# A change to a kernel

A Trainium2 kernel in raw Bass. Each change is traced through the code before it is run; then its result is given, and at the end why.

## The inputs

From the reference program:

~~~python
D_MODEL = 1024
BATCH = 1
SEQ = 128
DEPTH = 1
DEC_BATCH = 1
DEC_SEQ = 512
PAST_LEN = 128
GRID_W = 64
MIX_W = D_MODEL
LRU_W = MIX_W // 2
LRU_BLOCKS = 8
LRU_BS = LRU_W // LRU_BLOCKS
LRU_CONV = 4
LRU_PAD_L = 2
LRU_PAD_R = 1
RGLRU_C = 8.0
GLA_W = MIX_W - LRU_W
GLA_HEADS = 4
GLA_DV = GLA_W // GLA_HEADS
GLA_DK = GLA_DV // 2
GLA_QK = GLA_HEADS * GLA_DK
GLA_RANK = 16
GLA_TAU = 16.0
GLA_CHUNK = 64
N_GROUPS = 4
EXP_PER_GROUP = 4
N_EXPERTS = N_GROUPS * EXP_PER_GROUP
TOP_K_IN_GROUP = 2
D_EXPERT = 256
EPS = 1e-6
IN_SIZES = (LRU_W, LRU_W, GLA_QK, GLA_QK, GLA_W, GLA_W, 2 * GLA_RANK)
IN_SPLITS = tuple(int(s) for s in np.cumsum(IN_SIZES)[:-1])
IN_COLS = int(sum(IN_SIZES))
kernel_name = "hybrid_lru_gla_hmoe_diffusion_step"
~~~

The reference program's inputs, by name, type and shape:

~~~text
x_prompt: float32 [1, 128, 1024]
x_sample: float32 [1, 512, 1024]
state_lru: float32 [1, 1, 2, 512]
state_gla: float32 [1, 1, 2, 4, 64, 128]
c: float32 [1, 1024]
c_ctx: float32 [1024]
ada_w: float32 [1, 1024, 6144]
ada_b: float32 [1, 6144]
norm1_g: float32 [1, 1024]
w_in: float32 [1, 1024, 2592]
conv_w: float32 [1, 4, 512]
conv_b: float32 [1, 512]
lru_wr: float32 [1, 2, 8, 64, 64]
lru_br: float32 [1, 2, 512]
lru_wi: float32 [1, 2, 8, 64, 64]
lru_bi: float32 [1, 2, 512]
lru_lam: float32 [1, 2, 512]
gla_wg: float32 [1, 2, 16, 256]
gla_bg: float32 [1, 2, 256]
gla_norm_g: float32 [1, 128]
w_out: float32 [1, 1024, 1024]
norm2_g: float32 [1, 1024]
router_gw: float32 [1, 1024, 4]
router_gb: float32 [1, 4]
router_ew: float32 [1, 1024, 16]
router_eb: float32 [1, 16]
exp_w13: float32 [1, 16, 1024, 512]
exp_w2: float32 [1, 16, 256, 1024]
final_g: float32 [1024]
~~~

## The kernel

This version passes the check below. Parts that the changes do not touch are left out, as marked.

~~~python
from contextlib import ExitStack
import concourse.bass as bass
from concourse import mybir
F32 = mybir.dt.float32
I32 = mybir.dt.int32
U32 = mybir.dt.uint32
ALU = mybir.AluOpType
ACT = mybir.ActivationFunctionType
AX = mybir.AxisListType
P = 128
EPS = 1e-6
GRID_W = 64
CHUNK = 64
RGLRU_C = 8.0
GLA_TAU = 16.0
def hybrid_step(nc, x_prompt, x_sample, state_lru, state_gla, c, c_ctx, ada_w, ada_b, norm1_g, w_in,
# ... lines 17 to 19 left out
    D = x_sample.shape[2]
    NS = x_sample.shape[1]
    NP = x_prompt.shape[1]
    N = NS + NP
    KD = D // P
    NT = N // P
    ST = NS // P
    LW = lru_br.shape[2]
    LC = LW // P
    LB = lru_wr.shape[3]
    HEADS, DK, DV = state_gla.shape[3:]
# ... lines 31 to 34 left out
    SC = NS // CHUNK
    NG = router_gw.shape[2]
    NE = router_ew.shape[2]
# ... lines 38 to 45 stand in the diff
    assert (D, N, LC, QT, DV, NE, DC, NT) == (1024, 640, 4, 2, P, 16, 2, 5)
# ... lines 47 to 52 left out
    with ctx:
        def sb(name, shape, dt=F32):
            return ctx.enter_context(nc.sbuf_tensor(name, shape, dt))
        def sem(name):
            return ctx.enter_context(nc.semaphore(name))
        W_WORDS = KD * 512
# ... lines 59 to 65 left out
        TMPW = 12 * N + LC * XLP + LC * N + XLP + 16 * P
# ... lines 67 to 100 left out
        rows = [[tmp[:, 0:D], tmp[:, D:2 * D], tmp[:, 4 * N:4 * N + D], tmp[:, 4 * N + D:4 * N + 2 * D]],
# ... lines 102 to 106 left out
        e13 = [r1[:, 0:W_WORDS], wring[:, 1, :], wring[:, 2, :], tmp[:, o0:o0 + W_WORDS]]
        e13 = [w.rearrange("p (k f) -> p k f", k=KD) for w in e13]
        mix_flat = mixT[:, :, :].rearrange("p k n -> p (k n)")
        e2 = [vtok[:, 0:DC * D], wring[:, 0, 0:DC * D], wring[:, 0, DC * D:2 * DC * D], mix_flat[:, 0:DC * D]]
        e2 = [w.rearrange("p (k f) -> p k f", k=DC) for w in e2]
        junk = r1[:, :].rearrange("p (t d) -> p t d", t=NT)
        gx = mix_flat[:, DC * D:DC * D + 3 * D].rearrange("p (b d) -> p b d", b=3)
        xgT = tmp[:, 0:2 * D].rearrange("p (b k n) -> p b k n", b=2, k=KD)
        xr = xres[:, 0:3, :]
        ob = xres[:, 3:5, :]
# ... lines 117 to 123 stand in the diff
        NSM = 89
# ... lines 125 to 140 left out
        ones = sb("ones", [P, P])
        before = sb("before", [P, P])
# ... lines 143 to 149 left out
        dec = sb("dec", [P, 4, NC])
# ... lines 151 to 157 stand in the diff
            spaces[space][0] += a * b
            return tmp[:, lo:lo + a * b].rearrange("p (a b) -> p a b", a=a)
        sel_a = scratch_of(2 * NT, P, "mid").rearrange("p (i t) n -> p i t n", i=2)
# ... lines 161 to 165 left out
        at8 = scratch_of(2, 8).bitcast(U32)
        le8 = scratch_of(1, 8)[:, 0, :]
        r4 = scratch_of(5, NT * NG).rearrange("p a (t e) -> p a t e", t=NT)
# ... lines 169 to 178 stand in the diff
        ov_sel_a = tmp[:, 14 * N:14 * N + 2 * NT * P].rearrange("p (n q) -> p n q", n=2 * NT)
        ov_sel_b = tmp[:, 14 * N + 2 * NT * P:14 * N + 2 * NT * (P + 2 * NOV)].rearrange("p (n q) -> p n q", n=2 * NT)
        rt3 = scratch_of(4, 2 * NT)
        rt = sb("rt", [P, 8, NT])
# ... lines 183 to 199 stand in the diff
        ps = ctx.enter_context(nc.psum_tensor("ps", [P, 3, 1024], F32))
        ms = ctx.enter_context(nc.psum_tensor("ms", [P, 2, 512], F32))
# ... lines 202 to 323 left out
        back_out = [sem(f"back_out{i}") for i in range(3)]
        z_half = sem("z_half")
        z_sum = sem("z_sum")
        z_root = sem("z_root")
        normed = sem("normed")
        rows_done = [sem(f"rows_done{i}") for i in range(2)]
# ... lines 330 to 341 left out
        tables = sem("tables")
# ... lines 343 to 348 stand in the diff
        x_turned = sem("x_turned")
        first_turned = sem("first_turned")
        first_taken = sem("first_taken")
        x_taken = sem("x_taken")
        hid = sem("hid")
# ... lines 354 to 357 left out
        y_done = sem("y_done")
# ... lines 359 to 385 left out
        def wait_taken(eng, name):
            who, n = count(name)
            eng.wait_ge(took[who], n)
# ... lines 389 to 397 left out
        def _(sp):
# ... lines 399 to 472 left out
            for kind in range(4):
# ... lines 474 to 510 stand in the diff
                with sp.Fori(0, NOV) as i:
                    with sp.If(n_over > i):
                        e = sp.value_load(eidi[0:1, bass.ds(i, 1)], min_val=0, max_val=NE - 1)
                        sp.dma_start(e13[0], exp_w13[0, bass.ds(e, 1)].rearrange("a (k p) f -> p (a k) f", p=P)).then_inc(ov["w"], 16)
                        sp.dma_start(e2[0], exp_w2[0, bass.ds(e, 1)].rearrange("a (k p) f -> p (a k) f", p=P)).then_inc(ov["w"], 16)
# ... lines 516 to 520 left out
        def _(pool):
            n_chain = [0]
            def link(ins):
                n_chain[0] += 1
                ins.then_inc(pool_chain, 1)
                pool.wait_ge(pool_chain, n_chain[0])
# ... lines 527 to 529 left out
            nc.gpsimd.affine_select(out=ident[:, :], in_=ident[:, :], compare_op=ALU.not_equal, fill=1.0, base=0,
                                    pattern=[[-1, P]], channel_multiplier=1).then_inc(consts, 1)
# ... lines 532 to 540 left out
            nc.gpsimd.affine_select(out=before[:, :], in_=ones[:, :], compare_op=ALU.is_gt, fill=0.0, base=0,
                                    pattern=[[1, P]], channel_multiplier=-1)
            nc.gpsimd.affine_select(out=mask[:, 0, :], in_=ones[:, :], compare_op=ALU.is_ge, fill=0.0, base=0,
                                    pattern=[[1, P]], channel_multiplier=-1)
            link(nc.gpsimd.affine_select(out=mask[:, 1, :], in_=ones[:, :], compare_op=ALU.is_ge, fill=0.0, base=0,
                                         pattern=[[-1, P]], channel_multiplier=1))
# ... lines 547 to 553 stand in the diff
            link(nc.gpsimd.memset(gd[:, :], 1.0))
# ... lines 555 to 566 left out
            def rows_at(col):
# ... lines 568 to 603 stand in the diff
            gather(0)
            gather(1)
            gather(2)
# ... lines 607 to 626 stand in the diff
                all_landed()
# ... lines 628 to 648 left out
        def _(act):
            A = nc.scalar.activation
            n_chain = [0]
            def chain(ins):
                n_chain[0] += 1
                ins.then_inc(act_chain, 1)
# ... lines 655 to 879 left out
            def silu_of(u):
# ... lines 881 to 883 left out
                A(sact[:, u % 2, :], ms[:, u % 2, 0:DE], ACT.Silu).then_inc(silu, 1)
            act.wait_ge(x_turned, 1)
            A(xgT[:, 0, KD // 2:, :].rearrange("p k n -> p (k n)"), ps[:, 0, 512:D], ACT.Copy).then_inc(x_taken, 1)
            silu_of(0)
            def row_roots(u):
                for h in range(2):
                    act.wait_ge(z_half, 2 * u + h + 1)
# ... lines 891 to 904 stand in the diff
            with act.If(n_over > 0):
                with act.Fori(0, NOV) as i:
                    with act.If(n_over > i):
                        act.wait_ge(ov["hid"], i + 1)
                        A(sact[:, 0, :], ms[:, 0, 0:DE], ACT.Silu).then_inc(ov["silu"], 1)
# ... lines 910 to 917 left out
        def _(pe):
            mm = nc.tensor.matmul
# ... lines 920 to 1185 left out
            for t in range(NT):
                wait_taken(pe, f"oT{t}")
                start(f"mx{t}")
                mix(t, 0, range(0, 4))
# ... lines 1190 to 1195 stand in the diff
                if t == 0:
# ... lines 1197 to 1199 left out
                if t:
                    pe.wait_ge(router_ready, 1)
# ... lines 1202 to 1207 stand in the diff
                    turn_rows(t, 0)
# ... lines 1209 to 1212 left out
            table(NT - 2)
# ... lines 1214 to 1227 stand in the diff
                if u:
                    pe.wait_ge(x_taken, u)
                for k in range(KD):
                    i = nc.tensor.transpose(ps[:, 0, k * P:(k + 1) * P], gx[:, u % 3, k * P:(k + 1) * P], ident[:, :])
                    if u == 0 and k == KD // 2 - 1:
                        i.then_inc(first_turned, 1)
                i.then_inc(x_turned, 1)
            def hidden(u, ks):
                b = u % 2
                if u == 0:
# ... lines 1238 to 1250 stand in the diff
                b = u % 2
# ... lines 1252 to 1256 left out
                i.then_inc(a_turned, 1)
# ... lines 1258 to 1281 stand in the diff
            n_over = pe.value_load(eidi[0:1, NOV:NOV + 1], min_val=0, max_val=NOV)
# ... lines 1283 to 1312 left out
        def _(dve):
            V = nc.vector
            tt_, ts_, stt = V.tensor_tensor, V.tensor_scalar, V.scalar_tensor_tensor
            n_chain = [0]
            def chain(ins):
                n_chain[0] += 1
                ins.then_inc(dve_chain, 1)
            def settle():
                dve.wait_ge(dve_chain, n_chain[0])
            def link(ins):
                chain(ins)
                settle()
# ... lines 1325 to 1337 left out
                V.tensor_reduce(dst, src, AX.X, ALU.add).then_inc(took["D"], 1)
# ... lines 1339 to 1359 left out
                V.tensor_copy(hT[:, k, :], ready(f"xT{k}")[:, 0:N]).then_inc(took["D"], 1)
# ... lines 1361 to 1620 left out
            def by_group(ap):
                return ap.rearrange("p (g e) -> p g e", g=NG)
            def choose(t):
# ... lines 1624 to 1637 left out
                link(V.tensor_reduce(le8[:, 0:EG], oh_scr[:, 0, t, :].rearrange("p (g e) -> p e g", g=NG), AX.X, ALU.add))
# ... lines 1639 to 1656 stand in the diff
                link(tt_(oh_scr[:, :, t, :], r16[:, 0:2, t, :], rk, ALU.mult))
                mine = rank.rearrange("p (i t) -> p t i", i=2)[:, t, :]
                link(V.tensor_reduce(mine, oh_scr[:, :, t, :], AX.X, ALU.add))
                tt_(sel_a[:, :, t, :], numbers[:, :].rearrange("p (a n) -> p a n", a=1).to_broadcast([P, 2, P]),
                    mine.rearrange("p (i a) -> p i a", a=1).to_broadcast([P, 2, P]), ALU.is_equal).then_inc(placed, 1)
            def gather_table(t):
                dve.wait_ge(tables, t + 1)
                if t:
# ... lines 1665 to 1670 stand in the diff
                scaled_rows(t, 0)
                if t >= 2:
                    gather_table(t - 2)
                if t == 0:
                    dve.wait_ge(shift_sums, 1)
                    link(tt_(cb[:, :, :], ms[:, 1, 0:2 * (NG + NE)].rearrange("p (s n) -> p s n", s=2),
                             rbias[:, :].rearrange("p (a e) -> p a e", a=1).to_broadcast([P, 2, NG + NE]), ALU.add))
# ... lines 1678 to 1683 stand in the diff
            gather_table(NT - 2)
            choose(NT - 1)
# ... lines 1686 to 1699 stand in the diff
            link(ts_(rt[:, 2, :], rt[:, 0, :], 1.0, None, ALU.add))
            link(tt_(rt[:, 2, :], rt[:, 2, :], rt[:, 5, :], ALU.mult))
            link(V.reciprocal(rt[:, 6, :], rt[:, 2, :]))
# ... lines 1703 to 1709 stand in the diff
                step(ts_(scr, code, float(FIN), -float(FAR), ALU.is_ge, ALU.mult))
                step(stt(out_row[:, 0, units], code, float(FAR - FIN), scr, ALU.add, ALU.add))
# ... lines 1712 to 1745 stand in the diff
                    link(V.tensor_reduce(eidf[:, 0:NOV], eid_c[:, :, :], AX.X, ALU.add))
# ... lines 1747 to 1749 left out
            def take_x(u):
                dve.wait_ge(x_turned, u + 1)
                if u >= 2:
                    dve.wait_ge(hid, u - 1)
                V.tensor_copy(xgT[:, u % 2, :, :].rearrange("p k n -> p (k n)"), ps[:, 0, :]).then_inc(x_taken, 1)
            def activate(u):
                b = u % 2
# ... lines 1757 to 1763 stand in the diff
                dve.wait_ge(a_turned, u + 1)
# ... lines 1765 to 1776 stand in the diff
            def add_rows(u):
                for h in range(2):
                    cols = slice(512 * h, 512 * h + 512)
                    dve.wait_ge(y_done, 2 * u + h + 1)
                    tt_(g2[:, cols], ps[:, 2, cols], g2[:, cols], ALU.mult).then_inc(y_taken, 1)
                    dve.wait_ge(y_taken, 2 * u + h + 1)
                    if h == 0:
# ... lines 1784 to 1811 stand in the diff
                def each(col, n):
                    return col.rearrange("p (c a) -> p c a", a=1).to_broadcast([P, 2 * NT, n])
# ... lines 1814 to 1820 stand in the diff
                dve.wait_ge(ov["made"], 3)
                tt_(rt3[:, 3, :].rearrange("p (i t) -> p i t", i=2), rt3[:, 3, :].rearrange("p (i t) -> p i t", i=2),
                    tokid[:, :].rearrange("p (a t) -> p a t", a=1).to_broadcast([P, 2, NT]), ALU.add).then_inc(ov["made"], 1)
                dve.wait_ge(ov["made"], 4)
                tt_(ov_sel_b[:, :, 0:NOV], ov_sel_b[:, :, NOV:2 * NOV], each(rt3[:, 3, :], NOV), ALU.mult).then_inc(ov["made"], 1)
# ... lines 1826 to 1837 left out
                step(ts_(coded[:, 1, units], coded[:, 0, units], float(FIN), -float(FIN), ALU.is_ge, ALU.mult))
# ... lines 1839 to 1845 stand in the diff
                        V.tensor_copy(ov_num[:, 1:2], prompt[:, bass.ds(i + NE, 1)])
# ... lines 1847 to 1849 left out
                        V.tensor_copy(ov_idx[:, 0:1], slot_tok[:, bass.ds(i + NE, 1)]).then_inc(ov["tok"], 1)
                        dve.wait_ge(ov["tok"], i + 1)
                        stt(g2, rows[1][3], ov_num[:, 1:2], rows[0][3], ALU.mult, ALU.add).then_inc(ov["g2"], 1)
                        dve.wait_ge(ov["xT"], i + 1)
                        V.tensor_copy(xgT[:, 0, :, :].rearrange("p k n -> p (k n)"), ps[:, 0, :]).then_inc(ov["xg"], 1)
# ... lines 1855 to 1893 left out
~~~

## The check

Each version is built for the chip and then run in the instruction-level simulator with its race detector on. The run must end, and the outputs must be finite and agree with the reference within bounds. A version can fail by a data race, a semaphore race, a deadlock, NaN or inf, wrong values, a read of memory that it has not written, or a refusal by the build. The simulator fills memory that was never written with NaN and refuses most reads of bytes that still belong to an earlier tile. The race detector takes semaphore waits and drains, with what follows from them, as order. Queue order serves between TensorE's matmuls and transposes, except in the row-tile case below; on another engine it does not order a compute instruction's write after an earlier compute instruction's read, whatever the distance. It also counts as data races, when nothing orders them, two engines on one PSUM bank and 32-partition quadrant, reads included; two matmuls from different row tiles of one tiling mode into one bank and quadrant; and two Pool instructions in which different Q7 cores both read or both write the same 16 partitions, the cores being counted from each operand's start partition. A wait on an engine's compute instruction covers its earlier compute instructions. Most reads of SBUF or PSUM bytes last written under another tensor's name are refused, padding included.

## Change 1, to the kernel above

~~~diff
--- before.py
+++ after.py
@@ -38,8 +38,10 @@
     EG = NE // NG
     DE = exp_w2.shape[2]
     DC = DE // P
-    NOV = 2 * N // P - 1
+    CAP = P - 32
+    NOV = 2 * N // (CAP + 1)
     NU = NE + NOV
+    NW = EG
     PAD = GRID_W + 3
     PADS = NS // GRID_W * PAD
     XLP = PADS + NP + 3
@@ -117,7 +119,16 @@
         g2 = tmp[:, 10 * N:10 * N + D]
         sq = tmp[:, 10 * N + D:10 * N + 2 * D]
         fing = tmp[:, 4 * N:4 * N + D]
-        order_of = [EG * g + j for j in range(EG) for g in range(NG)]
+        shared_col = {0: 3, 2: 2 * NG, 3: 3 * NG + 1}
+        block_cols = [0, 1, 2, 4, 5, 6, 7, 9, 10, 11, 14, 15, 12]
+        load_cols = [0, 3, 1, 2, 4, 5, 6, 7, 9, 8, 10, 11, 14, 13, 15, 12]
+        load_slot = [0, 1, 2, 3, 0, 2, 1, 3, 0, 2, 1, 3, 0, 1, 2, 3]
+        freed_by = [None] * 4 + [0, 1, 2, 2, 3, 4, 5, 6, 7, 8, 9, 9]
+        NB = len(block_cols)
+        W1 = 3
+        def block_loads(u):
+            own, wave = block_cols[u], block_cols[u] // NG
+            return load_cols.index(own), load_cols.index(shared_col[wave]) if wave in shared_col else None
         sact = tmp[:, 10 * N + 2 * D:10 * N + 2 * D + 2 * DE].rearrange("p (b f) -> p b f", b=2)
         act_sb = vtok[:, DC * D:DC * D + 2 * DE].rearrange("p (b f) -> p b f", b=2)
         aT = gd[:, 0:2 * DE].rearrange("p (b k n) -> p b k n", b=2, k=DC)
@@ -151,7 +162,7 @@
         st = sb("st", [P, 4, NT])
         rw = sb("rw", [P, KD, NG + NE])
         rbias = sb("rbias", [P, NG + NE])
-        spaces = {"mid": [4 * N + 2 * D, 10 * N], "end": [14 * N + 5 * D, TMPW]}
+        spaces = {"mid": [4 * N + 2 * D, 10 * N], "end": [14 * N + 5 * D, TMPW], "low": [2 * D + 64, 4 * N]}
         def scratch_of(a, b, space="end"):
             lo, hi = spaces[space]
             assert lo + a * b <= hi
@@ -169,10 +180,11 @@
         r16 = scratch_of(3, NT * NE).rearrange("p a (t e) -> p a t e", t=NT)
         csum = scratch_of(NT, NE)
         tok_sel = scratch_of(2, NT * NE)
-        th_scr = csum.rearrange("p a b -> p (a b)")[:, 0:NE * (NT - 1)].rearrange("p (a b) -> p a b", a=NE)
-        eid_c = tok_sel.rearrange("p a b -> p (a b)")[:, 0:NOV * NE].rearrange("p (a b) -> p a b", a=NOV)
+        th_scr = csum.rearrange("p a b -> p (a b)")[:, 0:NE * NT].rearrange("p (a b) -> p a b", a=NE)
         tok_sel = tok_sel.rearrange("p a (t e) -> p a t e", t=NT)
-        gate_sel = scratch_of(2, NT * 2 * NE).rearrange("p a (t h e) -> p a t h e", t=NT, h=2)
+        gate_sel = scratch_of(2, NT * 2 * NE)
+        eid_c = gate_sel.rearrange("p a b -> p (a b)")[:, 0:NOV * NE].rearrange("p (a b) -> p a b", a=NOV)
+        gate_sel = gate_sel.rearrange("p a (t h e) -> p a t h e", t=NT, h=2)
         oh_scr = scratch_of(2, NT * NE).rearrange("p a (t e) -> p a t e", t=NT)
         rt2 = scratch_of(6, 2 * NT)
         tok_sum = scratch_of(1, NE)[:, 0, :]
@@ -183,17 +195,29 @@
         xb = rt[:, :, :].rearrange("p a t -> p (a t)")[:, 0:2 * LC].rearrange("p (c s) -> p c s", c=LC)
         numbers = sb("numbers", [P, P])
         tokid = sb("tokid", [P, NT])
-        thresholds = sb("thresholds", [P, NT - 1])
+        thresholds = sb("thresholds", [P, NT])
         cnt = sb("cnt", [P, 6, NE])
         eidf = sb("eidf", [P, NOV + 1])
         eidi = sb("eidi", [P, NOV + 1], I32)
         slot_tok = sb("slot_tok", [P, NU], I32)
-        slot_gate = sb("slot_gate", [P, NU])
+        ordi = sb("ordi", [P, NE], I32)
         FIN, FAR = 1024, 4096
-        coded = scratch_of(2, NU)
-        prompt = scratch_of(1, NU)[:, 0, :]
+        coded = scratch_of(2, NU, "low")
+        prompt = scratch_of(1, NU, "low")[:, 0, :]
+        gate_last = scratch_of(2, NU, "low")
+        slot_gate, slot_last = gate_last[:, 0, :], gate_last[:, 1, :]
         back_row = sb("back_row", [P, NU], I32)
-        out_row = scratch_of(2, NU).bitcast(I32)
+        out_row = scratch_of(2, NU, "low").bitcast(I32)
+        load_key = scratch_of(1, NE, "low")[:, 0, :]
+        key_end = scratch_of(1, NG, "low")[:, 0, :]
+        in_wave = scratch_of(NW, NE, "low")
+        wave_of = scratch_of(1, NE, "low")[:, 0, :]
+        cap_of = scratch_of(1, NE, "low")[:, 0, :]
+        ordf = scratch_of(1, NE, "low")[:, 0, :]
+        tok_table = scratch_of(1, NE, "low")[:, 0, :]
+        tok_rows = scratch_of(1, NE, "low")[:, 0, :]
+        wave_scr = scratch_of(NW, NE, "low")
+        gate_scr = scratch_of(2, NW * NE).rearrange("p h (w e) -> p h w e", w=NW)
         un = scratch_of(5, NE, "mid")
         ov_idx = sb("ov_idx", [P, 4], I32)
         ov_num = sb("ov_num", [P, 2])
@@ -343,6 +367,9 @@
         gates_placed = sem("gates_placed")
         gate_table = sem("gate_table")
         routed = sem("routed")
+        summed = sem("summed")
+        counted = sem("counted")
+        ordered = sem("ordered")
         e13_in = [sem(f"e13_in{i}") for i in range(4)]
         e2_in = [sem(f"e2_in{i}") for i in range(4)]
         gx_in = [sem(f"gx_in{i}") for i in range(3)]
@@ -474,37 +501,50 @@
                 load_row(1, kind)
             sp.wait_ge(lfin_t_out, 1)
             sp.dma_start(state_lru_new[0, 0].rearrange("s (c n) -> (s c) n", n=P), lfin_t[:, :]).then_inc(outs, 16)
-            def load13(u):
-                w = exp_w13[0, order_of[u]].rearrange("(k p) f -> p k f", p=P)
-                sp.dma_start(e13[u % 4], w).then_inc(e13_in[u % 4], 16)
-            def load2(u):
-                w = exp_w2[0, order_of[u]].rearrange("(k p) f -> p k f", p=P)
-                sp.dma_start(e2[u % 4], w).then_inc(e2_in[u % 4], 16)
-            load13(0)
-            load2(0)
-            load13(1)
+            def expert_of(n):
+                c = load_cols[n]
+                return sp.value_load(ordi[0:1, c:c + 1], min_val=0, max_val=NE - 1)
+            def load13(n, e):
+                w = exp_w13[0, bass.ds(e, 1)].rearrange("a (k p) f -> p (a k) f", p=P)
+                sp.dma_start(e13[load_slot[n]], w).then_inc(e13_in[load_slot[n]], 16)
+            def load2(n, e):
+                w = exp_w2[0, bass.ds(e, 1)].rearrange("a (k p) f -> p (a k) f", p=P)
+                sp.dma_start(e2[load_slot[n]], w).then_inc(e2_in[load_slot[n]], 16)
             for t in range(NT):
+                if t == 1:
+                    sp.wait_ge(ordered, 1)
+                    first = [expert_of(n) for n in range(4)]
+                    load13(0, first[0])
+                    load2(0, first[0])
+                    load13(1, first[1])
+                if t == NT - 1:
+                    wait_taken(sp, "mx4")
+                    load13(2, first[2])
                 sp.wait_ge(h2_ready, t + 1)
                 sp.dma_start(h2_d[t * P:(t + 1) * P, :], h2[:, t % 2, :]).then_inc(h2_out[t % 2], 16)
                 sp.wait_ge(x1_half, 2 * t + 2)
                 sp.dma_start(xacc_d[t * P:(t + 1) * P, :], xres[:, t, :]).then_inc(x1_out, 16)
-            wait_taken(sp, "mx4")
+            load2(1, first[1])
             sp.wait_ge(gx_in[0], 16)
-            load2(1)
-            load13(2)
-            load2(2)
+            load2(2, first[2])
             sp.wait_ge(logits_ready, NT)
             for i in range(2):
                 sp.wait_ge(h2_out[i], 16 * ((NT - i + 1) // 2))
-            load13(3)
-            load2(3)
+            load13(3, first[3])
+            load2(3, first[3])
             sp.wait_ge(h2_ready, NT)
             sp.dma_start(fing, final_g.rearrange("(a n) -> a n", a=1).to_broadcast([P, D])).then_inc(fg_in, 16)
-            for u in range(4, NE):
-                sp.wait_ge(hid, u - 3)
-                load13(u)
-                sp.wait_ge(y_done, 2 * (u - 3))
-                load2(u)
+            sp.wait_ge(ordered, 2)
+            before_it = None
+            for n in range(4, NE + 1):
+                if n < NE:
+                    e = expert_of(n)
+                    sp.wait_ge(hid, freed_by[n] + 1)
+                    load13(n, e)
+                if n > 4:
+                    sp.wait_ge(y_done, 2 * (freed_by[n - 1] + 1))
+                    load2(n - 1, before_it)
+                before_it = e
             sp.wait_ge(moe_done, 1)
             n_over = sp.value_load(eidi[0:1, NOV:NOV + 1], min_val=0, max_val=NOV)
             with sp.If(n_over > 0):
@@ -547,7 +587,8 @@
             link(nc.gpsimd.memset(mask[0:CHUNK, 0, CHUNK:P], 0.0))
             link(nc.gpsimd.memset(mask[CHUNK:P, 1, 0:CHUNK], 0.0))
             nc.gpsimd.iota(numbers[:, :], pattern=[[1, P]], base=0, channel_multiplier=0, allow_small_or_imprecise_dtypes=True)
-            nc.gpsimd.iota(thresholds[:, :], pattern=[[P, NT - 1]], base=P, channel_multiplier=0, allow_small_or_imprecise_dtypes=True)
+            nc.gpsimd.iota(thresholds[:, :], pattern=[[P, NT]], base=0, channel_multiplier=0, allow_small_or_imprecise_dtypes=True)
+            nc.gpsimd.memset(slot_tok[:, :], 0)
             nc.gpsimd.iota(tokid[:, :], pattern=[[P, NT]], base=-N, channel_multiplier=1, allow_small_or_imprecise_dtypes=True) \
                 .then_inc(consts, 1)
             wait_taken(pool, "g3")
@@ -568,36 +609,38 @@
                 return bass.IndirectOffsetOnAxis(ap=col.bitcast(U32), axis=0)
             def gather(u):
                 b = u % 3
-                e = order_of[u]
+                e = block_cols[u]
                 if u >= 3:
                     pool.wait_ge(x_turned, u - 2)
                 pool.indirect_dma_start(gx[:, b, :], None, h2_d[:, :], rows_at(slot_tok[:, e:e + 1]),
                                         bounds_check=N - 1, oob_is_err=False).then_inc(gx_in[b], 16)
             def gather_residual(u):
-                e = order_of[u]
+                e = block_cols[u]
                 if u >= 3:
                     pool.wait_ge(back_out[u % 3], 16 * (u // 3))
-                if u >= 3 + NG:
-                    pool.wait_ge(normed, u - 3 - NG + 1)
+                if u in (10, 11):
+                    pool.wait_ge(back_out[(u - 2) % 3], 16 * ((u - 2) // 3 + 1))
+                if u >= 3 + W1:
+                    pool.wait_ge(normed, u - 3 - W1 + 1)
                 pool.indirect_dma_start(xr[:, u % 3, :], None, xacc_d[:, :], rows_at(slot_tok[:, e:e + 1]),
                                         bounds_check=N - 1, oob_is_err=False).then_inc(xr_in[u % 3], 16)
             def put_back(u):
-                e = order_of[u]
+                e = block_cols[u]
                 pool.wait_ge(z_half, 2 * u + 2)
                 pool.indirect_dma_start(xacc_d[:, :], rows_at(back_row[:, e:e + 1]), xr[:, u % 3, :], None,
                                         bounds_check=N - 1, oob_is_err=False).then_inc(back_out[u % 3], 16)
             def give_out(u):
-                e = order_of[u]
-                pool.wait_ge(normed, u - NG + 1)
+                e = block_cols[u]
+                pool.wait_ge(normed, u - W1 + 1)
                 pool.indirect_dma_start(y_sample[0], rows_at(out_row[:, 0, e:e + 1]), ob[:, u % 2, :], None,
                                         bounds_check=NS - 1, oob_is_err=False).then_inc(rows_done[u % 2], 16)
                 pool.indirect_dma_start(y_prompt[0], rows_at(out_row[:, 1, e:e + 1]), ob[:, u % 2, :], None,
                                         bounds_check=NP - 1, oob_is_err=False).then_inc(rows_done[u % 2], 16)
             def all_landed():
                 for i in range(3):
-                    pool.wait_ge(back_out[i], 16 * ((NE - i + 2) // 3))
+                    pool.wait_ge(back_out[i], 16 * ((NB - i + 2) // 3))
                 for i in range(2):
-                    pool.wait_ge(rows_done[i], 32 * (NE - NG) // 2)
+                    pool.wait_ge(rows_done[i], 32 * (NB - W1) // 2)
             pool.wait_ge(routed, 1)
             for i in range(2):
                 pool.wait_ge(h2_out[i], 16 * ((NT - i + 1) // 2))
@@ -607,20 +650,21 @@
             pool.wait_ge(x1_out, 16 * NT)
             gather_residual(0)
             gather_residual(1)
+            pool.wait_ge(routed, 2)
             gather(3)
-            for u in range(NE):
-                if u + 4 < NE:
+            for u in range(NB):
+                if u + 4 < NB:
                     gather(u + 4)
-                if u > NG:
+                if u > W1:
                     give_out(u - 1)
                 if u == 0:
                     pool.wait_ge(decoded, 1)
-                if u + 1 < NE:
+                if u + 1 < NB:
                     put_back(u)
-                if u + 2 < NE:
+                if u + 2 < NB:
                     gather_residual(u + 2)
-            give_out(NE - 1)
-            put_back(NE - 1)
+            give_out(NB - 1)
+            put_back(NB - 1)
             pool.wait_ge(moe_done, 1)
             n_over = pool.value_load(eidi[0:1, NOV:NOV + 1], min_val=0, max_val=NOV)
             with pool.If(n_over > 0):
@@ -891,14 +935,14 @@
                     cols = slice(512 * h, 512 * h + 512)
                     A(sq[:, cols], xr[:, u % 3, cols], ACT.Square, accum_out=un[:, h, u:u + 1]).then_inc(z_sum, 1)
                     if h == 0:
-                        act.wait_ge(z_sum, 3 * (u - NG) + 1)
+                        act.wait_ge(z_sum, 3 * (u - W1) + 1)
                         A(un[:, 2, u:u + 1], un[:, 0, u:u + 1], ACT.Identity, bias=eps[:, 0:1], scale=1 / D).then_inc(z_sum, 1)
-                act.wait_ge(z_sum, 3 * (u - NG) + 3)
+                act.wait_ge(z_sum, 3 * (u - W1) + 3)
                 A(un[:, 3, u:u + 1], un[:, 1, u:u + 1], ACT.Sqrt, bias=un[:, 2, u:u + 1], scale=1 / D).then_inc(z_root, 1)
-            for u in range(NE):
-                if u + 1 < NE:
+            for u in range(NB):
+                if u + 1 < NB:
                     silu_of(u + 1)
-                if u >= NG:
+                if u >= W1:
                     row_roots(u)
             n_over = act.value_load(eidi[0:1, NOV:NOV + 1], min_val=0, max_val=NOV)
             act.sem_inc(moe_done, 1)
@@ -1190,6 +1234,8 @@
                 if t:
                     turn_rows(t - 1, 0)
                     turn_rows(t - 1, 1)
+                if t == 2:
+                    pe.wait_ge(ordered, 1)
                 if t >= 2:
                     table(t - 2)
                 mix(t, 0, range(4, KD)).then_inc(mx_half, 1)
@@ -1202,6 +1248,9 @@
                     router(t - 1, 0)
                     router(t - 1, 1)
                 mix(t, 1, range(0, 6))
+                if t == 1:
+                    pe.wait_ge(summed, 1)
+                    mm(ms[:, 1, 384:384 + NE], ones[:, :], csum[:, 0, :], start=True, stop=True, skip_group_check=True)
                 if t:
                     rank(t - 1)
                 if t == NT - 1:
@@ -1214,14 +1263,16 @@
             turn_rows(NT - 1, 1)
             router(NT - 1, 1)
             rank(NT - 1)
+            pe.wait_ge(summed, 2)
+            mm(ps[:, 1, 512:512 + NE], ones[:, :], csum[:, NT - 1, :], start=True, stop=True, skip_group_check=True).then_inc(counted, 1)
             table(NT - 1)
-            pe.wait_ge(gates_placed, 1)
-            mm(ms[:, 0, 256:256 + NE], ones[:, :], csum[:, NT - 1, :], start=True, stop=True, skip_group_check=True)
-            for n in range(2 * NT):
-                i = mm(ms[:, 0, 288:288 + 2 * NE], sel_a[:, n // NT, n % NT, :],
-                       gate_sel[:, n // NT, n % NT, :, :].rearrange("p h e -> p (h e)"), start=(n == 0),
-                       stop=(n == 2 * NT - 1), skip_group_check=True)
-            i.then_inc(gate_table, 1)
+            def gates_by_place():
+                pe.wait_ge(gates_placed, 1)
+                for n in range(2 * NT):
+                    i = mm(ps[:, 1, 544:544 + 2 * NE], sel_a[:, n // NT, n % NT, :],
+                           gate_sel[:, n // NT, n % NT, :, :].rearrange("p h e -> p (h e)"), start=(n == 0),
+                           stop=(n == 2 * NT - 1), skip_group_check=True)
+                i.then_inc(gate_table, 1)
             def turn_x(u):
                 b = u % 2
                 pe.wait_ge(gx_in[u % 3], 16 * (u // 3 + 1))
@@ -1238,13 +1289,22 @@
                     pe.wait_ge(first_taken, 1)
                 else:
                     pe.wait_ge(x_taken, u + 1)
-                pe.wait_ge(e13_in[u % 4], 16 * (u // 4 + 1))
+                own, shared = block_loads(u)
+                pe.wait_ge(e13_in[load_slot[own]], 16 * (own // 4 + 1))
+                if shared is not None:
+                    pe.wait_ge(e13_in[load_slot[shared]], 16 * (shared // 4 + 1))
                 if u >= 2:
                     pe.wait_ge(act_ready, u - 1)
                 for k in ks:
                     if u == 0 and k == KD // 2:
                         pe.wait_ge(x_taken, 1)
-                    i = mm(ms[:, b, :], xgT[:, b, k, :], e13[u % 4][:, k, :], start=(k == 0), stop=(k == KD - 1))
+                    if shared is None:
+                        i = mm(ms[:, b, :], xgT[:, b, k, :], e13[load_slot[own]][:, k, :], start=(k == 0), stop=(k == KD - 1))
+                        continue
+                    for r in range(0, P, 32):
+                        w = e13[load_slot[own if r < CAP else shared]]
+                        i = mm(ms[r:r + 32, b, :], xgT[:, b, k, r:r + 32], w[:, k, :], start=(k == 0), stop=(k == KD - 1),
+                               skip_group_check=True)
                 if k == KD - 1:
                     i.then_inc(hid, 1)
             def turn_a(u):
@@ -1258,24 +1318,34 @@
             def output(u):
                 b = u % 2
                 pe.wait_ge(a_taken, u + 1)
-                pe.wait_ge(e2_in[u % 4], 16 * (u // 4 + 1))
+                own, shared = block_loads(u)
+                pe.wait_ge(e2_in[load_slot[own]], 16 * (own // 4 + 1))
+                if shared is not None:
+                    pe.wait_ge(e2_in[load_slot[shared]], 16 * (shared // 4 + 1))
                 for half in range(2):
                     if u:
                         pe.wait_ge(y_taken, 2 * u - 1 + half)
+                    cols = slice(half * 512, (half + 1) * 512)
                     for k in range(DC):
-                        i = mm(ps[:, 2, half * 512:(half + 1) * 512], aT[:, b, k, :], e2[u % 4][:, k, half * 512:(half + 1) * 512],
-                               start=(k == 0), stop=(k == DC - 1))
+                        if shared is None:
+                            i = mm(ps[:, 2, cols], aT[:, b, k, :], e2[load_slot[own]][:, k, cols], start=(k == 0), stop=(k == DC - 1))
+                            continue
+                        for r in range(0, P, 32):
+                            w = e2[load_slot[own if r < CAP else shared]]
+                            i = mm(ps[r:r + 32, 2, cols], aT[:, b, k, r:r + 32], w[:, k, cols], start=(k == 0), stop=(k == DC - 1),
+                                   skip_group_check=True)
                     i.then_inc(y_done, 1)
             turn_x(0)
             hidden(0, range(KD))
             turn_x(1)
-            for u in range(NE):
-                if u + 1 < NE:
+            gates_by_place()
+            for u in range(NB):
+                if u + 1 < NB:
                     hidden(u + 1, range(0, KD // 2))
                 turn_a(u)
-                if u + 2 < NE:
+                if u + 2 < NB:
                     turn_x(u + 2)
-                if u + 1 < NE:
+                if u + 1 < NB:
                     hidden(u + 1, range(KD // 2, KD))
                 output(u)
             pe.wait_ge(moe_done, 1)
@@ -1639,18 +1709,22 @@
                 largest(1, le8[:, :])
                 link(tt_(r4[:, 3:5, t, :], numbers[:, 0:EG].rearrange("p (a e) -> p a e", a=1).to_broadcast([P, 2, EG]),
                          at8[:, 1, 0:2].rearrange("p (i a) -> p i a", a=1).to_broadcast([P, 2, EG]), ALU.is_equal))
-                chain(ts_(rt3[:, 0, :].rearrange("p (i t) -> p t i", i=2)[:, t, :], at8[:, 1, 0:2], 0.5 / EG, None, ALU.mult))
+                chain(ts_(rt3[:, 0, :].rearrange("p (i t) -> p t i", i=2)[:, t, :], at8[:, 1, 0:2], 1.0, None, ALU.mult))
                 pair = r4[:, 3:5, t, :].rearrange("p i (a e) -> p i a e", a=1).to_broadcast([P, 2, NG, EG])
                 link(tt_(r16[:, 0:2, t, :].rearrange("p i (g e) -> p i g e", g=NG), pair,
                          r4[:, 2, t, :].rearrange("p (i g a) -> p i g a", i=1, a=1).to_broadcast([P, 2, NG, EG]), ALU.mult))
                 tt_(r16[:, 2, t, :], r16[:, 0, t, :], r16[:, 1, t, :], ALU.add).then_inc(choice, 1)
                 chain(ts_(tok_sel[:, :, t, :], r16[:, 0:2, t, :], tokid[:, t:t + 1], None, ALU.mult))
                 dve.wait_ge(choice, t + 1)
-                if t:
+                if t == 1:
+                    dve.wait_ge(summed, 1)
+                if t == 0:
+                    V.tensor_copy(csum[:, 0, :], r16[:, 2, 0, :]).then_inc(summed, 1)
+                elif t == NT - 1:
+                    tt_(csum[:, t, :], csum[:, t - 1, :], r16[:, 2, t, :], ALU.add).then_inc(summed, 1)
+                else:
                     chain(tt_(csum[:, t, :], csum[:, t - 1, :], r16[:, 2, t, :], ALU.add))
-                else:
-                    chain(V.tensor_copy(csum[:, 0, :], r16[:, 2, 0, :]))
-            rank, number, base, beyond, pos, unit = (rt2[:, n, :] for n in range(6))
+            rank, over, base, beyond, pos, unit = (rt2[:, n, :] for n in range(6))
             def put(t):
                 dve.wait_ge(ranks, t + 1)
                 rk = ms[:, 1, 128 + t * NE:128 + (t + 1) * NE].rearrange("p (a e) -> p a e", a=1).to_broadcast([P, 2, NE])
@@ -1665,6 +1739,56 @@
                     link(tt_(tok_sum, ms[:, 1, 256:256 + NE], tok_sum, ALU.add))
                 else:
                     link(V.tensor_copy(tok_sum, ms[:, 1, 256:256 + NE]))
+            place_in_group = numbers[:, 0:EG].rearrange("p (a e) -> p a e", a=1).to_broadcast([P, NG, EG])
+            def group_end(op):
+                link(V.tensor_reduce(key_end, by_group(wave_scr[:, 0, :]), AX.X, op))
+                return key_end.rearrange("p (g a) -> p g a", a=1).to_broadcast([P, NG, EG])
+            def name_experts(waves):
+                link(tt_(wave_scr[:, waves, :], in_wave[:, waves, :],
+                         numbers[:, 0:NE].rearrange("p (a e) -> p a e", a=1).to_broadcast([P, waves.stop - waves.start, NE]), ALU.mult))
+                cols = slice(NG * waves.start, NG * waves.stop)
+                link(V.tensor_reduce(ordf[:, cols], wave_scr[:, waves, :].rearrange("p w (g e) -> p (w g) e", e=EG), AX.X, ALU.add))
+                V.tensor_copy(ordi[:, cols], ordf[:, cols]).then_inc(ordered, 1)
+            def first_wave():
+                link(stt(by_group(wave_scr[:, 0, :]), by_group(ms[:, 1, 384:384 + NE]), float(EG), place_in_group, ALU.mult, ALU.add))
+                least = group_end(ALU.min)
+                link(tt_(by_group(in_wave[:, 0, :]), by_group(wave_scr[:, 0, :]), least, ALU.is_equal))
+                name_experts(slice(0, 1))
+            def later_waves():
+                dve.wait_ge(counted, 1)
+                link(V.tensor_copy(cnt[:, 0, :], ps[:, 1, 512:512 + NE]))
+                link(stt(by_group(load_key), by_group(cnt[:, 0, :]), float(EG), place_in_group, ALU.mult, ALU.add))
+                link(stt(load_key, load_key, 1.0, in_wave[:, 0, :], ALU.add, ALU.subtract))
+                link(ts_(in_wave[:, 2, :], in_wave[:, 0, :], -1.0, 1.0, ALU.mult, ALU.add))
+                link(tt_(wave_scr[:, 0, :], load_key, in_wave[:, 2, :], ALU.mult))
+                most = group_end(ALU.max)
+                link(tt_(by_group(in_wave[:, 1, :]), by_group(wave_scr[:, 0, :]), most, ALU.is_equal))
+                link(stt(wave_scr[:, 0, :], in_wave[:, 0, :], float(FAR), load_key, ALU.mult, ALU.add))
+                least = group_end(ALU.min)
+                link(tt_(by_group(in_wave[:, 3, :]), by_group(wave_scr[:, 0, :]), least, ALU.is_equal))
+                link(tt_(in_wave[:, 2, :], in_wave[:, 2, :], in_wave[:, 1, :], ALU.subtract))
+                link(tt_(in_wave[:, 2, :], in_wave[:, 2, :], in_wave[:, 3, :], ALU.subtract))
+                name_experts(slice(1, NW))
+                link(stt(wave_of, in_wave[:, 2, :], 2.0, in_wave[:, 1, :], ALU.mult, ALU.add))
+                link(stt(wave_of, in_wave[:, 3, :], 3.0, wave_of, ALU.mult, ALU.add))
+                link(ts_(cap_of, in_wave[:, 1, :], float(P - CAP), float(CAP), ALU.mult, ALU.add))
+            def fill_shared(wave, dst_rows, src_rows):
+                src = shared_col[wave]
+                for b, c in enumerate(block_cols[u] for u in range(NB) if block_cols[u] // NG == wave):
+                    i = V.tensor_copy(dst_rows(slice(CAP, P), c), src_rows(slice(32 * b, 32 * b + 32), src))
+                    if b < 2:
+                        chain(i)
+                return i
+            def tok_place(rows, c):
+                return slot_tok[rows, c:c + 1]
+            def tok_row(rows, c):
+                return tok_rows[rows, c:c + 1]
+            def gate_place(rows, c):
+                return gate_last[rows, :, c:c + 1]
+            def by_wave(dst, table, waves, scr):
+                n = waves.stop - waves.start
+                link(tt_(scr, table.rearrange("p (a e) -> p a e", a=1).to_broadcast([P, n, NE]), in_wave[:, waves, :], ALU.mult))
+                link(V.tensor_reduce(dst, scr.rearrange("p w (g e) -> p (w g) e", e=EG), AX.X, ALU.add))
             dve.wait_ge(consts, 3)
             for t in range(NT):
                 residual(t, 0)
@@ -1678,6 +1802,8 @@
                 if t:
                     choose(t - 1)
                     put(t - 1)
+                if t == 1:
+                    first_wave()
                 residual(t, 1)
                 scaled_rows(t, 1)
                 normed_rows(t)
@@ -1686,14 +1812,35 @@
             put(NT - 1)
             tt_(r4[:, 0, :, :], lg[:, :, NE:NE + NG], top8[:, 0, :, 0:1].to_broadcast([P, NT, NG]), ALU.subtract).then_inc(gready, 1)
             tt_(rt[:, 7, :], top8[:, 1, :, 1], top8[:, 1, :, 0], ALU.subtract).then_inc(eready, 1)
-            link(stt(rt3[:, 1, :], rank, float(P), rt3[:, 0, :], ALU.is_ge, ALU.add))
+            dve.wait_ge(tables, NT)
+            link(stt(tok_table, ms[:, 1, 256:256 + NE], float(N), tok_sum, ALU.add, ALU.add))
+            by_wave(tok_rows[:, 0:NG], tok_table, slice(0, 1), wave_scr[:, 0:1, :])
+            chain(V.tensor_copy(slot_tok[0:CAP, 0:NG], tok_rows[0:CAP, 0:NG]))
+            fill_shared(0, tok_place, tok_row).then_inc(routed, 1)
+            later_waves()
+            dve.wait_ge(first_turned, 1)
+            V.tensor_copy(xgT[:, 0, 0:KD // 2, :].rearrange("p k n -> p (k n)"), ps[:, 0, 0:512]).then_inc(first_taken, 1)
+            by_wave(tok_rows[:, NG:NE], tok_table, slice(1, NW), wave_scr[:, 1:NW, :])
+            link(V.tensor_copy(slot_tok[:, NG:NE], tok_rows[:, NG:NE]))
+            chain(fill_shared(2, tok_place, tok_row))
+            fill_shared(3, tok_place, tok_row).then_inc(routed, 1)
+            oh = r16[:, 0:2, :, :]
+            def pick(dst, what):
+                link(tt_(oh_scr[:, :, :, :], oh, what, ALU.mult))
+                link(V.tensor_reduce(dst.rearrange("p (i t) -> p i t", i=2), oh_scr[:, :, :, :], AX.X, ALU.add))
+            def across(row):
+                return row.rearrange("p (a b e) -> p a b e", a=1, b=1).to_broadcast([P, 2, NT, NE])
+            pick(unit, across(wave_of))
+            pick(over, across(cap_of))
+            link(tt_(over, rank, over, ALU.subtract))
+            link(stt(rt3[:, 1, :], rt3[:, 0, :], float(NW), unit, ALU.add, ALU.subtract))
+            link(stt(rt3[:, 1, :], over, 0.0, rt3[:, 1, :], ALU.is_ge, ALU.mult))
+            link(tt_(rt3[:, 1, :], rt3[:, 1, :], unit, ALU.add))
             when = rt3[:, 1, :].rearrange("p (i t) -> p i t", i=2)
             last = rt3[:, 2, :].rearrange("p (i t) -> p i t", i=2)
             link(tt_(last, when, when[:, ::-1, :], ALU.is_gt))
             link(tt_(gate_sel[:, :, :, 1, :], r16[:, 0:2, :, :],
                      last.rearrange("p i (t a) -> p i t a", a=1).to_broadcast([P, 2, NT, NE]), ALU.mult))
-            dve.wait_ge(tables, NT)
-            stt(slot_tok[:, 0:NE], ms[:, 1, 256:256 + NE], float(N), tok_sum, ALU.add, ALU.add).then_inc(routed, 1)
             dve.wait_ge(gexp, 1)
             dve.wait_ge(eexp, 1)
             link(V.tensor_reduce(rt[:, 5, :], r4[:, 1, :, :], AX.X, ALU.add))
@@ -1703,7 +1850,6 @@
             link(tt_(rt[:, 7, :], rt[:, 6, :], rt[:, 0, :], ALU.mult))
             gates_of = rt[:, 6:8, :].rearrange("p i (t a) -> p i t a", a=1).to_broadcast([P, 2, NT, NE])
             tt_(gate_sel[:, :, :, 0, :], r16[:, 0:2, :, :], gates_of, ALU.mult).then_inc(gates_placed, 1)
-            oh = r16[:, 0:2, :, :]
             def decode(units, step):
                 code, scr = coded[:, 0, units], coded[:, 1, units]
                 step(V.tensor_copy(back_row[:, units], code))
@@ -1712,34 +1858,31 @@
                 step(ts_(scr, code, float(FIN + NS), -float(FAR), ALU.is_ge, ALU.mult))
                 step(stt(out_row[:, 1, units], code, float(FAR - FIN - NS), scr, ALU.add, ALU.add))
                 step(ts_(prompt[:, units], slot_tok[:, units], float(NS), None, ALU.is_ge))
-            def pick(dst, what):
-                link(tt_(oh_scr[:, :, :, :], oh, what, ALU.mult))
-                link(V.tensor_reduce(dst.rearrange("p (i t) -> p i t", i=2), oh_scr[:, :, :, :], AX.X, ALU.add))
-            def across(row):
-                return row.rearrange("p (a b e) -> p a b e", a=1, b=1).to_broadcast([P, 2, NT, NE])
             def full_units(dst, src, op, n, scr):
-                m = NT - 1
+                m = NT
                 link(tt_(scr, src.rearrange("p (n a) -> p n a", a=1).to_broadcast([P, n, m]),
                          thresholds[:, :].rearrange("p (a m) -> p a m", a=1).to_broadcast([P, n, m]), op))
                 link(V.tensor_reduce(dst, scr, AX.X, ALU.add))
             dve.wait_ge(gate_table, 1)
-            link(V.tensor_copy(cnt[:, 0, :], ms[:, 0, 256:256 + NE]))
-            chain(V.tensor_copy(slot_gate[:, 0:NE], ms[:, 0, 288:288 + NE]))
-            link(stt(coded[:, 0, 0:NE], ms[:, 0, 288 + NE:288 + 2 * NE], float(FIN), slot_tok[:, 0:NE], ALU.mult, ALU.add))
+            for n in range(2):
+                by_wave(gate_last[:, n, 0:NE], ps[:, 1, 544 + n * NE:544 + (n + 1) * NE], slice(0, NW), gate_scr[:, n, :, :])
+            for wave in shared_col:
+                link(fill_shared(wave, gate_place, gate_place))
+            link(stt(coded[:, 0, 0:NE], slot_last[:, 0:NE], float(FIN), slot_tok[:, 0:NE], ALU.mult, ALU.add))
             def count_units(part):
                 if part == 0:
-                    pick(number, across(numbers[:, 0:NE]))
-                    full_units(cnt[:, 1, :], cnt[:, 0, :], ALU.is_gt, NE, th_scr[:, 0:NE, :])
+                    link(tt_(cnt[:, 5, :], cnt[:, 0, :], cap_of, ALU.subtract))
+                    full_units(cnt[:, 1, :], cnt[:, 5, :], ALU.is_gt, NE, th_scr[:, 0:NE, :])
                     link(V.tensor_tensor_scan(cnt[:, 2, :], ones[:, 0:NE], cnt[:, 1, :], 0.0, ALU.mult, ALU.add))
-                    link(stt(cnt[:, 3, :], cnt[:, 2, :], float(NE - 1), cnt[:, 1, :], ALU.add, ALU.subtract))
+                    link(tt_(cnt[:, 3, :], cnt[:, 2, :], cnt[:, 1, :], ALU.subtract))
                 elif part == 1:
                     pick(base, across(cnt[:, 3, :]))
-                    full_units(beyond, rank, ALU.is_ge, 2 * NT, th_scr[:, 0:2 * NT, :])
-                    link(stt(pos, beyond, -float(P), rank, ALU.mult, ALU.add))
+                    full_units(beyond, over, ALU.is_ge, 2 * NT, th_scr[:, 0:2 * NT, :])
+                    link(stt(pos, beyond, -float(P), over, ALU.mult, ALU.add))
+                    link(ts_(pos, pos, float(P), None, ALU.add))
                     link(tt_(base, base, beyond, ALU.add))
-                    link(tt_(base, base, number, ALU.subtract))
-                    link(stt(base, beyond, 1.0, base, ALU.min, ALU.mult))
-                    link(tt_(unit, number, base, ALU.add))
+                    link(stt(unit, beyond, 1.0, base, ALU.min, ALU.mult))
+                    link(ts_(unit, unit, -1.0, None, ALU.add))
                 elif part == 2:
                     link(tt_(eid_c[:, :, :], cnt[:, 2, :].rearrange("p (a e) -> p a e", a=1).to_broadcast([P, NOV, NE]),
                              numbers[:, 0:NOV].rearrange("p (n a) -> p n a", a=1).to_broadcast([P, NOV, NE]), ALU.is_le))
@@ -1757,7 +1900,7 @@
                 dve.wait_ge(silu, u + 1)
                 if u >= 2:
                     dve.wait_ge(a_turned, u - 1)
-                e = order_of[u]
+                e = block_cols[u]
                 stt(act_sb[:, b, :], sact[:, b, :], slot_gate[:, e:e + 1], ms[:, b, DE:2 * DE], ALU.mult, ALU.mult).then_inc(act_ready, 1)
             def take_a(u):
                 b = u % 2
@@ -1765,12 +1908,10 @@
                 if u >= 2:
                     dve.wait_ge(y_done, 2 * (u - 1))
                 V.tensor_copy(aT[:, b, :, :].rearrange("p k n -> p (k n)"), ps[:, 1, 0:DE]).then_inc(a_taken, 1)
-            dve.wait_ge(first_turned, 1)
-            V.tensor_copy(xgT[:, 0, 0:KD // 2, :].rearrange("p k n -> p (k n)"), ps[:, 0, 0:512]).then_inc(first_taken, 1)
             take_x(1)
             link(tt_(rows[1][3], rows[1][3], rows[0][3], ALU.subtract))
             def row_gates(u):
-                e = order_of[u]
+                e = block_cols[u]
                 if u:
                     dve.wait_ge(z_half, 2 * u)
                 link(stt(g2, rows[1][3], prompt[:, e:e + 1], rows[0][3], ALU.mult, ALU.add))
@@ -1784,28 +1925,28 @@
                         dve.wait_ge(xr_in[u % 3], 16 * (u // 3 + 1))
                     tt_(xr[:, u % 3, cols], xr[:, u % 3, cols], g2[:, cols], ALU.add).then_inc(z_half, 1)
             def norm_rows(u):
-                dve.wait_ge(z_root, u - NG + 1)
+                dve.wait_ge(z_root, u - W1 + 1)
                 link(V.reciprocal(un[:, 4, u:u + 1], un[:, 3, u:u + 1]))
-                if u == NG:
+                if u == W1:
                     dve.wait_ge(fg_in, 16)
-                if u >= NG + 2:
-                    dve.wait_ge(rows_done[u % 2], 32 * ((u - NG) // 2))
+                if u >= W1 + 2:
+                    dve.wait_ge(rows_done[u % 2], 32 * ((u - W1) // 2))
                 stt(ob[:, u % 2, :], xr[:, u % 3, :], un[:, 4, u:u + 1], fing, ALU.mult, ALU.mult).then_inc(normed, 1)
             activate(0)
             decode(slice(0, NE), link)
             dve.sem_inc(decoded, 1)
-            for u in range(NE):
+            for u in range(NB):
                 take_a(u)
                 row_gates(u)
-                if u + 2 < NE:
+                if u + 2 < NB:
                     take_x(u + 2)
-                if u > NG:
+                if u > W1:
                     norm_rows(u - 1)
-                if u + 1 < NE:
+                if u + 1 < NB:
                     activate(u + 1)
                 add_rows(u)
                 count_units(u)
-            norm_rows(NE - 1)
+            norm_rows(NB - 1)
             dve.wait_ge(moe_done, 1)
             n_over = dve.value_load(eidi[0:1, NOV:NOV + 1], min_val=0, max_val=NOV)
             with dve.If(n_over > 0):
@@ -1814,7 +1955,7 @@
                 def rows_of(row, n):
                     return row.rearrange("p (a n) -> p a n", a=1).to_broadcast([P, 2 * NT, n])
                 tt_(ov_sel_a[:, :, :], rows_of(numbers[:, :], P), each(pos, P), ALU.is_equal).then_inc(ov["made"], 1)
-                tt_(ov_sel_b[:, :, NOV:2 * NOV], rows_of(numbers[:, NE:NU], NOV), each(unit, NOV), ALU.is_equal) \
+                tt_(ov_sel_b[:, :, NOV:2 * NOV], rows_of(numbers[:, 0:NOV], NOV), each(unit, NOV), ALU.is_equal) \
                     .then_inc(ov["made"], 1)
                 dve.wait_ge(ov["made"], 2)
                 ts_(rt3[:, 3, :], rt3[:, 2, :], float(FIN), None, ALU.mult).then_inc(ov["made"], 1)
@@ -1839,7 +1980,7 @@
                 step(tt_(slot_tok[:, units], coded[:, 0, units], coded[:, 1, units], ALU.add))
                 decode(units, step)
                 for i in range(2):
-                    dve.wait_ge(rows_done[i], 32 * (NE - NG) // 2)
+                    dve.wait_ge(rows_done[i], 32 * (NB - W1) // 2)
                 with dve.Fori(0, NOV) as i:
                     with dve.If(n_over > i):
                         V.tensor_copy(ov_num[:, 0:1], slot_gate[:, bass.ds(i + NE, 1)])
~~~

### Trace

1. Hunks in order.
- Constants: `CAP` = 96, `NOV` = 1280 // 97 = 13, `NU` = 29, `NW` = 4.
- `order_of` gives way to `block_cols` (`NB` = 13), `load_cols`, `load_slot`, `freed_by`; `W1` = 3.
- New scratch space "low" in `tmp`; `eid_c` moves into `gate_sel`; `thresholds` and `th_scr` get NT columns; `slot_gate` moves into `tmp`; `ordi`, `gate_scr`.
- Semaphores `summed`, `counted`, `ordered`.
- SP: expert loads indexed through `ordi`, moved into the `t` loop.
- Pool: memset of `slot_tok`, loops over NB, `routed` 2, an extra `back_out` wait.
- ACT: loops over NB, counts from W1.
- PE: counts to `ms[:, 1, 384:400]` and `ps[:, 1, 512:528]`; gate table to `ps[:, 1, 544:576]`; matmuls split by 32 output partitions.
- DVE: wave tables, `fill_shared`, the `first_turned` copy moved up, overflow arithmetic.

2. Space. "low" runs from 2112 to 2560, 448 words. Demand: 58 + 29 + 58 + 58 + 16 + 4 + 64 + 5·16 + 64 = 431. It fits. It lies above `xgT` (0:2048), `rows[0][0]` and `rows[0][1]`, and below `rows[0][2]` at 2560. "end" gives up 145 words and takes `gate_scr`, 128. `eid_c` needs 208 of 320; `th_scr` 80 of 80. The SBUF total cannot be formed.

3. `e13` slots. Block u needs loads (own, shared): u0 (0,1), u1 (2,1), u2 (3,1), u3 (4), u4 (5), u5 (6), u6 (7), u7 (8,9), u8 (10,9), u9 (11,9), u10 (12,13), u11 (14,13), u12 (15,13). Each group of four loads covers slots 0 to 3 once, so `16 * (own // 4 + 1)` is the right count. Reuse: load 4 takes slot 0 after `hid` 1; load 5 slot 2 after u1; load 6 slot 1 (shared load 1, last user u2) after `hid` 3; load 10 slot 1 after u5; load 12 slot 0 after u7; load 13 slot 1 after u8; load 14 slot 2 (load 9, last user u9) after `hid` 10; load 15 slot 3 after u9. Each matches `freed_by`. `e2` follows the same list on `y_done`.

4. Does SP's order close a cycle with PE? PE issues hidden(u+1) before output(u). `load2(4)` follows `load13(5)`, which needs `hid` 2; output(3) comes later. Load 9 needs `hid` 5, behind `load2(7)` on `y_done` 6; hidden(7) needs it. `load13(13)` needs `hid` 9 and `load2(12)` `y_done` 16 (u7); hidden(10) comes after output(8). `load13(14)` needs `hid` 10, `load2(13)` `y_done` 18, both earlier than hidden(11). No cycle.

5. `load13(2, first[2])` now runs before the last `h2` store, after `wait_taken(sp, "mx4")`, the same wait as before. `load2(1)` into `wring[:, 0, ...]` loses only the `gx_in[0]` wait and still follows "mx4". The use of the `wring` slots is left out.

6. `summed`. choose(0) increments to 1; PE at t == 1 waits for it after `router(0, ·)`, which choose(0) needs. choose(1) waits `summed` 1 before reading `csum[:, 0]`. choose(4) reads `csum[:, 3]`, settled by the links in put(3), and increments to 2.

7. The count in `ms[:, 1, 384:400]`. `first_wave` reads it with no wait of its own, but put(0) waits `ranks` 1 and `rank(0)` follows that matmul on PE; a wait on an engine's compute instruction covers its earlier compute instructions. Bank conflict afterwards? PE next writes bank `ms[:, 1]` in `table(0)`, now behind `pe.wait_ge(ordered, 1)`, which follows the linked read. The matmul itself sits between router(0, 1) and rank(0), after `summed`, so after DVE's `cb` read and after choose(0), which needed the logits. Its `start=True` clears bits over the bank, per the Trainium skill, "PSUM — Partial Sum Buffer", while no printed group is open. The bodies of `router` and `rank` are left out.

8. `ps[:, 1, 512:]` is the second bank of `ps[:, 1]`; `take_a` reads the first. PE writes the count, increments `counted`; DVE copies it in `later_waves`. `gates_by_place` waits `gates_placed`, incremented later on DVE than that linked copy. DVE reads 544:576 after `gate_table` 1. Earlier readers of this bank are left out; `summed` 2 comes after DVE's residual work of t = 4.

9. New DVE order against PE and Pool. `routed` 1, gather(0), turn_x(0), `first_turned`, then DVE's copy, `first_taken`, hidden(0). hidden(0) needs loads 0 and 1 only. turn_x(1) waits `x_taken` 1, given by ACT. `gates_placed` precedes `take_x(1)` on DVE and needs `gexp`, `eexp`, which ACT gives before the MoE part. `silu_of(0)`'s waits are left out. `dve.wait_ge(gate_table, 1)` is met, since PE reaches it through turn_x(1) without `take_x(1)`. Column 4 is first gathered after `routed` 2.

10. DVE neighbours in `fill_shared`. Wave 0: the chained copy writes `slot_tok[0:96, 0:4]`, the fills write rows 96:128 of columns 0 to 2, and read `tok_rows`, linked. Disjoint. Rows 96:128 of column 3 hold the memset 0, read by `decode`; DVE's `consts` 3 wait covers it, the memset standing before the `tokid` increment. Waves 2 and 3 overwrite rows of a linked copy. Wave 2 blocks: columns 9, 10, 11 from column 8 rows 0:32, 32:64, 64:96. Wave 3: 14, 15, 12 from 13. All 32-partition copies start on a quadrant and have one input. `wave_scr` reuse follows links each time; `ordi` is written in disjoint columns under `ordered` 1 and 2.

11. Split matmuls. Output `ms[r:r+32, b]` gives column tile r, both operands at partition 0, one row tile. Each quadrant has its own `start` at k == 0, and the Trainium skill, "PSUM — Partial Sum Buffer", states that groups in different quadrants of a bank are independent. Tile position 96 is listed as legal in the Trainium skill, "TensorE: Matmul & The Clock Gate".

12. Order through `xacc_d`. A token's two experts share a group and so have different waves. Blocks: wave 0 u0–2, wave 1 u3–6 (group u−3), wave 2 u7–9, wave 3 u10–12. gather_residual(u) has waited `back_out` up to put_back(u−3). u3 (group 0): put 0; column 3 is group 3, so its rows are not needed. u4: put 1. u5: put 2. u6 (group 3): all. u7 (groups 1, 0 shared): puts 3, 4, covered. u8 (group 2): put 5. u9 (group 3): put 6. u10 (groups 2, 1): needs u8, the added wait `back_out[2]` 48 = puts 2, 5, 8. u11 (groups 3, 1): u9, `back_out[0]` 64. u12 (groups 0, 1): put 9 and earlier. put_back(8) is issued before gather_residual(10). Closed.

13. Final counts. `back_out`: 80, 64, 64 for puts {0,3,6,9,12}, {1,4,7,10}, {2,5,8,11}. `rows_done`: u3..12, five per parity, 160 each. `rows_done[u % 2]` at u5 is 32, give_out(3). `un` has 16 columns.

14. Values. `when` = wave, or 4 + index on overflow; two distinct experts of a group never tie, and a wave 0 row is last only never, since its partner has a later wave. Outside wave 0, `load_key` = 4·cnt + place + 1 is distinct within a group, so max and min pick one expert each. `over` = rank − cap; `beyond` 1 gives `pos` = over, `unit` = base; in-capacity rows get `pos` in 32..127 but `unit` −1, matching no column. Units total at most 1280 // 97 = 13.

15. No fault follows from the printed lines. The riskiest new access is `first_wave`'s read of `ms[:, 1, 384:400]`, closed by `ranks` before it and `pe.wait_ge(ordered, 1)` after. Remaining risk lies in left-out users of "low" and `ps[:, 1]`. The forecast is a pass.

Verdict before the run: it passes the check (chance of passing: 62 in 100).

### Result

The version passed the check. It also gave the right result on a Trainium2 chip.

## Why change 1 passed

A near version read memory that it had not written, or went out of bounds:

~~~text
RuntimeError: Attempt to read data for sbuf tensor slot_tok (id: 46) accessed memory that's partially uninitialized
~~~

From that version to this one:

~~~diff
--- before.py
+++ after.py
@@ -589,4 +589,5 @@
             nc.gpsimd.iota(numbers[:, :], pattern=[[1, P]], base=0, channel_multiplier=0, allow_small_or_imprecise_dtypes=True)
             nc.gpsimd.iota(thresholds[:, :], pattern=[[P, NT]], base=0, channel_multiplier=0, allow_small_or_imprecise_dtypes=True)
+            nc.gpsimd.memset(slot_tok[:, :], 0)
             nc.gpsimd.iota(tokid[:, :], pattern=[[P, NT]], base=-N, channel_multiplier=1, allow_small_or_imprecise_dtypes=True) \
                 .then_inc(consts, 1)
~~~

The weakest place is the partial fill of `slot_tok`. Before `routed` 1, DVE writes `slot_tok[0:CAP, 0:NG]`, rows 0:96 of columns 0 to 3, and `fill_shared(0, tok_place, tok_row)` writes rows 96:128 of columns 0, 1 and 2, the wave 0 blocks. Column 3 is `shared_col[0]` and has no block, so rows 96:128 of it are written by no DVE instruction; the later copy covers only `slot_tok[:, NG:NE]`. Yet `stt(coded[:, 0, 0:NE], slot_last[:, 0:NE], float(FIN), slot_tok[:, 0:NE], ...)` and the `prompt` line of `decode` read all 128 partitions of columns 0:16.

The rule comes from the check and the message: a VectorE read of SBUF bytes never written is refused, whether or not the value is used. The passing kernel wrote `slot_tok[:, 0:NE]` whole, so it had no gap.

`nc.gpsimd.memset(slot_tok[:, :], 0)` closes the gap. It stands before the `tokid` iota that increments `consts`, and DVE's `dve.wait_ge(consts, 3)` likely covers it. Without it the near version stopped on "slot_tok ... partially uninitialized"; the message names no instruction, so the `coded` line is the likely reader. No gather or scatter indexes column 3, as `block_cols` omits it, so a chip would likely give right outputs without the memset (not run).

The trace in hindsight. Step 10 decided it: it found rows 96:128 of column 3 written only by the memset and ordered by `consts` 3; the first printed reader is the `coded` line, ahead of `decode`. Step 2 is false in "gives up 145 words": the old `NOV` was 9 and the old `NU` 25, so `coded`, `prompt` and `out_row` held 50 + 25 + 50 = 125 words, and with the 128 of `gate_scr` the "end" space grows by 3. Step 14 is false in "`pos` in 32..127", since a wave 1 expert has `cap_of` 128 and rank 0 gives `pos` 0. Steps 5, 7, 8 and 9 rested on left-out lines, and step 10 on the unprinted count of `consts`; the pass settles them for this run.

To carry over. When a full-tile write is replaced by writes to row and column slices, list the rows and columns that no slice covers and check every later full-width read against them, including columns whose values are never used.
